# A change to a kernel

A Trainium2 kernel in raw Bass. Each change is traced through the code before it is run; then its result is given, and at the end why.

## The inputs

From the reference program:

~~~python
D_MODEL = 2048
BATCH = 1
SEQ = 256
DEPTH = 1
SSM_EXPAND = 2
D_INNER = SSM_EXPAND * D_MODEL
SSM_HEAD_DIM = 64
SSM_HEADS = D_INNER // SSM_HEAD_DIM
SSM_GROUPS = 8
SSM_STATE = 128
SSM_CONV = 4
SSM_CHUNK = 128
SSM_GN = SSM_GROUPS * SSM_STATE
SSM_CONV_DIM = D_INNER + 2 * SSM_GN
ATTN_HEADS = 32
ATTN_KV_HEADS = 4
ATTN_HEAD_DIM = 64
ATTN_GROUP = ATTN_HEADS // ATTN_KV_HEADS
ATTN_WIDTH = ATTN_HEADS * ATTN_HEAD_DIM
KV_WIDTH = ATTN_KV_HEADS * ATTN_HEAD_DIM
WINDOW = 128
N_BRANCH = 2
D_FF = 5632
FFN_CONV = 3
NORM_EPS = 1e-5
IN_SPLITS = (D_INNER, D_INNER + SSM_CONV_DIM, D_INNER + SSM_CONV_DIM + SSM_HEADS,
             D_INNER + SSM_CONV_DIM + SSM_HEADS + ATTN_WIDTH,
             D_INNER + SSM_CONV_DIM + SSM_HEADS + ATTN_WIDTH + KV_WIDTH,
             D_INNER + SSM_CONV_DIM + SSM_HEADS + ATTN_WIDTH + 2 * KV_WIDTH)
IN_PROJ_DIM = D_INNER + SSM_CONV_DIM + SSM_HEADS + ATTN_WIDTH + 2 * KV_WIDTH + N_BRANCH * D_MODEL
def setup_inputs(seed: int = 0) -> dict:
    key = jax.random.key(seed)
    ks = jax.random.split(key, 20)
    f32 = jnp.float32
    L = DEPTH
    def nrm(k, shape, scale):
        return jax.random.normal(k, shape, f32) * scale
    dt0 = jnp.exp(jax.random.uniform(ks[5], (L, SSM_HEADS), f32, np.log(1e-3), np.log(1e-1)))
    dt_bias = dt0 + jnp.log(-jnp.expm1(-dt0))
    return {
        'x': nrm(ks[0], (BATCH, SEQ, D_MODEL), 1.0),
        'attn_norm_w': 1.0 + nrm(ks[1], (L, D_MODEL), 0.02),
        'w_in': nrm(ks[2], (L, D_MODEL, IN_PROJ_DIM), D_MODEL ** -0.5),
        'ssm_conv_w': nrm(ks[3], (L, SSM_CONV, SSM_CONV_DIM), SSM_CONV ** -0.5),
        'ssm_conv_b': nrm(ks[4], (L, SSM_CONV_DIM), 0.02),
        'dt_bias': dt_bias,
        'a_log': jnp.log(jax.random.uniform(ks[6], (L, SSM_HEADS), f32, 1.0, 16.0)),
        'd_skip': 1.0 + nrm(ks[7], (L, SSM_HEADS), 0.02),
        'ssm_norm_w': 1.0 + nrm(ks[8], (L, D_INNER), 0.02),
        'attn_sinks': nrm(ks[9], (L, ATTN_HEADS), 0.5),
        'w_ssm_out': nrm(ks[10], (L, D_INNER, D_MODEL), D_INNER ** -0.5),
        'w_attn_out': nrm(ks[11], (L, ATTN_WIDTH, D_MODEL), ATTN_WIDTH ** -0.5),
        'w_o': nrm(ks[12], (L, D_MODEL, D_MODEL), D_MODEL ** -0.5),
        'ffn_norm_w': 1.0 + nrm(ks[13], (L, D_MODEL), 0.02),
        'w_ffn_in': nrm(ks[14], (L, D_MODEL, 2 * D_FF), D_MODEL ** -0.5),
        'ffn_conv_w': nrm(ks[15], (L, FFN_CONV, D_FF), FFN_CONV ** -0.5),
        'ffn_conv_b': nrm(ks[16], (L, D_FF), 0.02),
        'w_ffn_out': nrm(ks[17], (L, D_FF, D_MODEL), D_FF ** -0.5),
        'final_norm_w': 1.0 + nrm(ks[18], (D_MODEL,), 0.02),
    }
def setup_inputs(seed=0):
    import zlib
    import numpy as np
    out = dict(_drawn_inputs(seed))
    spreads = {}
    factors = {'attn_norm_w': 3.119,
     'ssm_conv_b': 3.874,
     'd_skip': 64.0,
     'ssm_norm_w': 5.382,
     'attn_sinks': 12.249,
     'ffn_norm_w': 3.886,
     'ffn_conv_b': 5.672,
     'final_norm_w': 8.07}
    for name, (base, spread) in spreads.items():
        noise = np.random.default_rng([zlib.crc32(name.encode()), seed]).standard_normal(out[name].shape)
        drawn = base * np.exp(spread * noise) if base else spread * noise
        out[name] = __import__('jax').numpy.asarray(drawn.astype(out[name].dtype))
    for name, factor in factors.items():
        out[name] = (out[name] * factor).astype(out[name].dtype)
    return out
~~~

## The kernel

This version passes the check below. Parts that the changes do not touch are left out, as marked.

~~~python
from contextlib import ExitStack
import concourse.bass as bass
from concourse import mybir
F32 = mybir.dt.float32
F32R = mybir.dt.float32r
ALU = mybir.AluOpType
ACT = mybir.ActivationFunctionType
AX = mybir.AxisListType
ds = bass.ds
P = 128
SEQ = 256
TT = SEQ // P
D = 2048
KD = D // P
DI = 4096
SH, HD = 64, 64
G, NS = 8, 128
HG = SH // G
GW = DI // G
# ... lines 20 to 22 left out
TAPS, FTAPS = 4, 3
EPS = 1e-5
BIG = 3.0e38
C_Z = 0
C_X = C_Z + DI
C_B = C_X + DI
C_C = C_B + G * NS
C_DT = C_C + G * NS
# ... lines 31 to 36 left out
W2 = 256
W5 = 512
U_DT = 0
U_KV = U_DT + 2
U_G, G_UN = U_KV + 8, 20
U_X, X_UN = U_G + G_UN * G, 16
U_Q, Q_UN = U_X + X_UN, 8
U_M, M_UN, M_IT = U_Q + Q_UN * (KVH - 1), 40, D // W5
U_O = U_M + M_UN * M_IT - 8
U_F, F_UN, F_IT = U_O + 32, 8, FF // W2
U_E, E_UN, E_IT = U_F + F_UN * F_IT, 2 * (FF // P) // 2, 2
UNITS = U_E + E_UN * E_IT
# ... lines 49 to 60 stand in the diff
_at = 0
for _n, _w in (("attn_norm", KD), ("ffn_norm", KD), ("conv_w", 48 * TAPS), ("conv_b", 48),
               ("ssm_norm", DI // P), ("ffn_conv_w", KF * FTAPS), ("ffn_conv_b", KF),
               ("dt_bias", 1), ("a_log", 1), ("d_skip", SH), ("sinks", AH)):
# ... lines 65 to 67 left out
def build(nc, x, params, w_in, w_ssm, w_attn, w_o, w_fi, w_fo, fnorm, out):
# ... lines 69 to 72 left out
    with ExitStack() as ctx:
        top = (nc.sbuf_base + 511) // 512 * 512
        end = nc.sbuf_usable_end
        def place(name, shape, at, dt=F32):
            size = 4
            for s in shape[1:]:
                size *= s
            assert at + size <= end, (name, at + size, end)
            return nc.alloc_sbuf_tensor_at(name, shape, dt, offset=at), (at + size + 31) // 32 * 32
# ... lines 82 to 87 left out
        ident, top = place("ident", [P, P], top)
# ... lines 89 to 93 left out
        rstd1, top = place("rstd1", [P, TT], top)
# ... lines 95 to 103 left out
        sgs, tail = place("sgs", [P, TT, W5], region + 112 * KB)
        sga, _ = place("sga", [P, TT, W5], tail)
# ... lines 106 to 119 left out
        dec, a = place("dec", [P, HG, 3, P], region + 32 * KB)
        cbm, a = place("cbm", [P, 3, P], a)
        ysum, a = place("ysum", [P, SEQ], a)
        act_rows, a = place("act_rows", [SH, SEQ], a)
# ... lines 124 to 130 stand in the diff
        assert a <= region + 80 * KB
        ysq, a = place("ysq", [P, 4, SEQ], region + 80 * KB)
        ktok, a = place("ktok", [P, TT, KVH, 2, HD], region + 80 * KB)
        dtw, a = place("dtw", [SH, 8, SEQ], a)
# ... lines 135 to 145 left out
        cum_rows = nc.dram_tensor("cum_rows", (G, HG * SEQ), F32, kind="Internal").ap()
# ... lines 147 to 154 left out
        sqo, a = place("sqo", [P, W5], a)
# ... lines 156 to 158 left out
        ps = ctx.enter_context(nc.psum_tensor("ps", [P, 8, 512], F32))
        A, B, M = 0, 2, 4
        def sem(name):
            return ctx.enter_context(nc.semaphore(name))
        raw_landed = [sem(f"raw_landed{i}") for i in range(SLOTS)]
        hi_ready, lo_ready, unit_used = sem("hi_ready"), sem("lo_ready"), sem("unit_used")
        pair_free = {A: sem("pair_a_free"), B: sem("pair_b_free")}
        x_landed = [[sem(f"x_landed{t}{j}") for j in range(2)] for t in range(TT)]
        h1_landed = [sem(f"h1_landed{t}") for t in range(TT)]
        par_landed, fw_landed = sem("par_landed"), sem("fw_landed")
        consts_ready, squares_done = sem("consts_ready"), sem("squares_done")
        mean_ready, rstd_ready = sem("mean_ready"), sem("rstd_ready")
        panel_added, rb_ready, rt_turned = sem("panel_added"), sem("rb_ready"), sem("rt_turned")
        norm_turned, uh_ready, u_ready = sem("norm_turned"), sem("uh_ready"), sem("u_ready")
        dt_abs, dt_exp, dt_done, dt_turned, dtt_ready = (sem("dt_abs"), sem("dt_exp"), sem("dt_done"),
                                                         sem("dt_turned"), sem("dtt_ready"))
        cum_done, acol_ready, cum_stored = sem("cum_done"), sem("acol_ready"), sem("cum_stored")
        k_turned, kdup_ready, k_cur, v_cur = sem("k_turned"), sem("kdup_ready"), sem("k_cur"), sem("v_cur")
        q_scaled = sem("q_scaled")
        scores_done, logits_done, max_ready = sem("scores_done"), sem("logits_done"), sem("max_ready")
# ... lines 179 to 185 stand in the diff
        y_summed, y_meaned, y_mean_ready, y_rstd = sem("y_summed"), sem("y_meaned"), sem("y_mean_ready"), sem("y_rstd")
        y_spread, y_rt, y_kept = sem("y_spread"), sem("y_rt"), sem("y_kept")
        ah_ready, al_ready = sem("ah_ready"), sem("al_ready")
        half_kept, cs_ready = sem("second_half_kept"), sem("cs_ready")
        sgs_ready, sga_ready = sem("sgs_ready"), sem("sga_ready")
        merged, m_turned, mh_ready, ml_ready = sem("merged"), sem("m_turned"), sem("mh_ready"), sem("ml_ready")
        gs_ready, fconv_first, fconv_done, gelu_ready = (
            sem("gs_ready"), sem("fconv_first"), sem("fconv_done"), sem("gelu_ready"))
        ht_ready, hh_ready, hl_ready = sem("ht_ready"), sem("hh_ready"), sem("hl_ready")
        tile0_done = sem("tile0_done")
        y_final, out_written = (sem("y_final_vector"), sem("y_final_scalar")), sem("out_written")
# ... lines 197 to 200 left out
        def _(sp):
# ... lines 202 to 210 left out
            def stream(s, d, name, k0, kt, c, w):
                load(s, d, wv[name][:, k0:k0 + kt, ds(c, w)], kt, w).then_inc(raw_landed[s % SLOTS], 16)
            def columns(s, d, name, c, k):
                for i in range(k // 4):
                    stream(s + i, d, name, 4 * i, 4, c, W2)
            def rows(s, d, name, c, k):
                for i in range(k // 2):
                    stream(s + i, d, name, 2 * i, 2, c, W5)
            for i in range(2):
# ... lines 220 to 222 left out
                stream(U_DT + i, 0, "in", 8 * i, 8, C_DT, P)
            rows(U_KV, 0, "in", C_K, KD)
            def group(g, d):
                for i in range(4):
# ... lines 227 to 235 stand in the diff
            group(0, 0)
            sp.wait_ge(acol_ready, 1)
            sp.dma_start(cum_rows.rearrange("g (h n) -> (g h) n", h=HG), act_rows[:]).then_inc(cum_stored, 16)
            group_end(0, 0)
            sp.wait_ge(cum_stored, 16)
            row_load(0)
            for g in range(1, G):
                group(g, g * G_UN)
                sp.wait_ge(rows_used, g)
                row_load(g)
                group_end(g, g * G_UN)
            columns(U_X, 0, "in", C_Q, KD)
            columns(U_X + 4, 0, "in", C_Q + W2, KD)
            rows(U_X + 8, 0, "in", C_GS, KD)
            with sp.Fori(1, KVH) as q:
                for j in range(2):
                    columns(U_Q + 4 * j, (q - 1) * Q_UN, "in", q * (2 * W2) + (C_Q + j * W2), KD)
            def merge_block(d, n):
                rows(U_M, d, "ssm", n, DI // P)
                rows(U_M + 16, d, "in", n + C_GA, KD)
                rows(U_M + 24, d, "attn", n, KD)
            with sp.Fori(0, M_IT - 1) as m:
                merge_block(m * M_UN, m * W5)
                rows(U_M + 32, m * M_UN, "in", m * W5 + (C_GS + W5), KD)
            merge_block((M_IT - 1) * M_UN, (M_IT - 1) * W5)
            rows(U_O, 0, "o", 0, KD)
# ... lines 262 to 264 left out
            for j in range(1, 4):
                rows(U_O + 8 * j, 0, "o", j * W5, KD)
            sp.dma_start(fw[:], fnorm.to_broadcast([P, D])).then_inc(fw_landed, 16)
            with sp.Fori(0, F_IT) as f:
                d = f * F_UN
                columns(U_F, d, "fi", f * W2, KD)
                columns(U_F + 4, d, "fi", f * W2 + FF, KD)
            with sp.Fori(0, E_IT) as e:
                for j in range(2):
                    rows(U_E + (KF // 2) * j, e * E_UN, "fo", e * (2 * W5) + j * W5, KF)
# ... lines 275 to 280 left out
        def _(po):
            po.memset(neghalf[:], -0.5)
            po.memset(inv_w[:], 1.0 / GW)
            po.memset(ident[:], 0.0)
# ... lines 285 to 291 left out
            po.affine_select(out=ident[:], in_=ident[:], compare_op=ALU.not_equal, fill=1.0,
# ... lines 293 to 322 left out
            def q_scaled_in(j, pair, n):
                po.wait_ge(pair_free[pair], n)
                q = qT[:, 2 * j:2 * j + 2, :]
                po.tensor_tensor(q, q, rt[:, None, :].to_broadcast([P, 2, SEQ]), ALU.mult).then_inc(q_scaled, 1)
# ... lines 327 to 342 left out
        def _(act):
            def hi_of(s, d):
                act.wait_ge(raw_landed[s % SLOTS], d * 4 + 16 * (s // SLOTS + 1))
                if s >= SLOTS:
                    act.wait_ge(unit_used, d + (s - SLOTS + 1))
                act.activation(hi[:, s % SLOTS, :], raw[:, s % SLOTS, :], ACT.Copy).then_inc(hi_ready, 1)
            def half_keep(pair, done):
                act.wait_ge(unit_used, done)
                act.activation(hb[:], ps[:, pair:pair + 2, SEQ:2 * SEQ], ACT.Copy).then_inc(half_kept, 1)
# ... lines 352 to 358 left out
            def norm_hi(name, base, panel):
                for k in range(4 * panel, 4 * panel + 4):
                    act.wait_ge(norm_turned, base + k + 1)
                    act.activation(uHL[:, k, 0, :], ps[:, M + k % 4, 0:SEQ], ACT.Identity,
                                   scale=pcol(name, k)).then_inc(uh_ready, 1)
# ... lines 364 to 372 left out
            act.wait_ge(unit_used, U_KV)
# ... lines 374 to 377 left out
            act.activation(dtw[:, 1, :], dtw[:, 1, :], ACT.Exp, scale=-1.0)
# ... lines 379 to 390 left out
            def att_turned(h, i):
                act.wait_ge(probs_turned, h * 4 + (i + 1))
                act.activation(pT[:, i % 2], ps[:, M + 2:M + 4, :].rearrange("p b n -> p (b n)")[:, 0:6 * P],
                               ACT.Copy).then_inc(pt_ready, 1)
            def att_keep(h, i):
                act.wait_ge(pv_done, h * 4 + (i + 1))
                act.activation(acts[:, ds(h * 4 + (NSM + i), 1), :].rearrange("p a n -> p (a n)"),
                               ps[:, M + 3, SEQ:2 * SEQ], ACT.Copy).then_inc(attn_out, 1)
            def att_side(h, u, older=True, newer=True):
                if u == 1 and older:
# ... lines 401 to 403 left out
                if u == 3:
                    if older:
# ... lines 406 to 409 left out
                if u == 5:
                    if older:
# ... lines 412 to 419 left out
            def conv_start(n, tiles):
                act.wait_ge(cs_ready, n)
                for i, (slot, ch) in enumerate(tiles):
                    act.activation(cv[:, slot, :], cs[:, i, :], ACT.Identity,
                                   scale=pcol("conv_w", ch * TAPS + (TAPS - 1)), bias=pcol("conv_b", ch)) \
                        .then_inc(conv_first, 1)
            def silu_conv(k):
                act.wait_ge(conv_done, k * 3 + 3)
# ... lines 428 to 435 stand in the diff
                for h in range(HG):
                    act.activation(dec[:, h, 2 * c, :], rows_b[:, h, c, :], ACT.Relu, scale=-1.0,
                                   bias=acol[:, c, ds(k * HG + h, 1)])
            def decays(k):
                act.drain()
                for c in (0, 2):
                    act.activation(dec[:, :, c, :], dec[:, :, c, :], ACT.Exp, scale=-1.0)
# ... lines 443 to 446 left out
                last.then_inc(decay_ready, 1)
            def rows_done(k):
                act.wait_ge(decay_ready, k + 1)
                act.sem_inc(rows_used, 1)
# ... lines 451 to 468 stand in the diff
                        conv_start(g * 3 + 2, ((0, g * 4), (1, g * 4 + 1)))
                    if u == 15:
                        conv_start(g * 3 + 3, ((2, g * 4 + 2), (3, g * 4 + 3)))
                    body(u)
            def ssd_side(k, u, at_squares=16):
                if u == 0:
                    drops(k, 0)
# ... lines 476 to 484 stand in the diff
                if u == 6:
                    rows_done(k)
                if u == at_squares:
                    y_squares(k)
            def keys_side(u):
                if u == 2:
                    act.wait_ge(unit_used, U_G)
                    act.wait_ge(rb_ready, 1)
                    for t in range(TT):
                        for i in range(2):
                            act.activation(ktok[:, t, :, i, :],
                                           ps[:, B + t, 0:KVH * HD].rearrange("p (h d) -> p h d", h=KVH), ACT.Copy, scale=rstd1[:, t:t + 1])
                        last = act.activation(vtok[:, t, :], ps[:, B + t, KVH * HD:2 * KVH * HD], ACT.Copy,
                                              scale=rstd1[:, t:t + 1])
                    last.then_inc(pair_free[B], 1)
                if u == 5:
                    act.wait_ge(k_turned, 1)
                    act.activation(kdup[:].rearrange("p (a h) n -> p a (h n)", a=2), ps[:, M + 2:M + 4, :],
                                   ACT.Copy, scale=HD ** -0.5).then_inc(kdup_ready, 1)
                if u == 13:
# ... lines 505 to 516 stand in the diff
                    act.activation(dst[:, t, :], ps[:, pair + t, :], ACT.Sigmoid,
# ... lines 518 to 528 stand in the diff
                    half_keep(B, U_X + 8)
                ssd_side(G - 1, u, 13)
            def q_second(h):
                act.wait_ge(pair_free[A], h + J_Q)
                half_keep(B, h * Q_UN + U_Q)
            def q_block(h, body, older=True):
                for u in range(Q_UN):
                    hi_of(U_Q + u, h * Q_UN)
                    if u == 2 and older:
                        q_second(h)
                    if u == 6:
                        act.wait_ge(pair_free[B], h + J_Q)
                        half_keep(A, h * Q_UN + (U_Q + 4))
                    body(u)
            def first_head(u):
                if u == 0:
                    gate(sgs, A, U_X + X_UN, sgs_ready)
                if u == 7:
                    act.wait_ge(y_kept, G)
                att_side(0, u, older=False)
            q_block(0, first_head, older=False)
# ... lines 550 to 554 left out
            with act.Fori(1, KVH - 1) as h:
# ... lines 556 to 565 left out
            for u in range(M_UN):
# ... lines 567 to 571 left out
                elif u < 11:
# ... lines 573 to 575 left out
                elif u == 11:
# ... lines 577 to 579 left out
                elif u < 14:
# ... lines 581 to 583 left out
            with act.Fori(1, M_IT - 1) as m:
# ... lines 585 to 588 left out
            def merged_hi(i):
                act.wait_ge(m_turned, i + 1)
                act.activation(mH[:, 4 * i:4 * i + 4, :], ps[:, M:M + 4, 0:SEQ],
# ... lines 592 to 621 left out
            def gate_start(f):
                act.wait_ge(gs_ready, f + 1)
                for i in range(2):
                    act.activation(gv[:, i, :], gs[:, i, :], ACT.Identity,
                                   scale=pcol("ffn_conv_w", f * (2 * FTAPS) + (i * FTAPS + FTAPS - 1)),
# ... lines 627 to 633 left out
            def gate_half(f):
                act.wait_ge(pair_free[B], f + J_OB)
                half_keep(A, f * F_UN + (U_F + 4))
            def value_half(f):
                act.wait_ge(pair_free[A], f + (J_OA + 1))
# ... lines 639 to 674 left out
            for t in range(TT):
                act.wait_ge(panel_added, 8 + t)
                act.drain()
                act.activation(sqo[:], h1[:, t, 3 * W5:D], ACT.Square, accum_out=ss[:, t, 3:4]).then_inc(squares_done, 1)
                act.wait_ge(rstd_ready, 3 + t)
                act.activation(yw[:, t, OUT_COLS[1]], yw[:, t, OUT_COLS[1]], ACT.Copy,
                               scale=rstd[:, t:t + 1]).then_inc(y_final[1], 1)
        @block.vector
        def _(ve):
# ... lines 684 to 687 left out
            def mean(n, t0=0, t1=TT):
                ve.tensor_reduce(ssum[:, t0:t1, None], ss[:, t0:t1, 0:n], op=ALU.add, axis=AX.X)
                ve.drain()
                ve.tensor_scalar(ssum[:, t0:t1], ssum[:, t0:t1], 1.0 / D, EPS, ALU.mult, ALU.add).then_inc(mean_ready, 1)
# ... lines 692 to 708 left out
            def halves(dst, pair, n):
                ve.wait_ge(half_kept, n)
                ve.tensor_tensor(dst, ps[:, pair:pair + 2, 0:SEQ], hb[:], ALU.add).then_inc(pair_free[pair], 1)
            def scaled(dst, pair, n):
                halves(dst, pair, n)
                ve.drain()
                return ve.tensor_tensor(dst, dst, rt[:, None, :].to_broadcast([P, 2, SEQ]), ALU.mult)
# ... lines 716 to 726 left out
            ve.tensor_tensor(W(0), ps[0:SH, A, 0:SEQ], hb[0:SH, 0], ALU.add).then_inc(pair_free[A], 1)
# ... lines 728 to 753 left out
            def dt_end():
                ve.scalar_tensor_tensor(out=W(5), in0=W(5), scalar=1.0, in1=W(3), op0=ALU.add, op1=ALU.mult)
                ve.drain()
                ve.scalar_tensor_tensor(out=W(0), in0=W(5), scalar=2.0, in1=W(2), op0=ALU.mult, op1=ALU.add)
                ve.drain()
                ve.tensor_scalar(W(6), W(0), dtw[:, 7, 0:1], -1.0, ALU.mult, ALU.mult).then_inc(dt_done, 1)
# ... lines 760 to 762 left out
            def dt_side(u):
# ... lines 764 to 771 left out
                if u == 8:
                    ve.wait_ge(dt_turned, 1)
                    ve.tensor_copy(dtt[:].rearrange("p a c n -> p (a c n)"), ps[:, M, 0:2 * TT * SH]).then_inc(dtt_ready, 1)
# ... lines 775 to 781 left out
            def att_logits(h, i):
                S = stat[:, i]
                ve.wait_ge(scores_done, h * 4 + (i + 1))
                for j in range(2):
                    last = ve.scalar_tensor_tensor(out=lg[:, i, j, :], in0=dist[:],
                                                   scalar=nslope[:, ds(h * HK + (2 * i + j), 1)],
                                                   in1=ps[:, M + j, 0:3 * P], op0=ALU.mult, op1=ALU.add)
# ... lines 789 to 797 left out
                ve.tensor_scalar(S[:, 1, :], S[:, 4, :], -1.0, None, ALU.mult)
                ve.tensor_tensor(pairs(S[:, 2, :]), sink, pairs(S[:, 4, :]), ALU.subtract).then_inc(max_ready, 1)
            def att_probs(h, i):
# ... lines 801 to 807 left out
                ve.tensor_tensor(lg[:, i, :, 0:P], lg[:, i, :, 0:P], r[:, :, 0:1].to_broadcast([P, 2, P]), ALU.mult)
                ve.tensor_tensor(lg[:, i, :, P:3 * P], lg[:, i, :, P:3 * P], r[:, :, 1:2].to_broadcast([P, 2, 2 * P]),
                                 ALU.mult).then_inc(probs_ready, 1)
            def att_first(h, u, older=True):
                if u in (0, 2) and older:
# ... lines 813 to 815 left out
            def att_side(h, u, older=True):
                if u == 0 and older:
# ... lines 818 to 820 left out
            def conv_scaled(pair, n):
                scaled(cs[:], pair, n).then_inc(cs_ready, 1)
            def conv_rest(n0, tiles):
                ve.wait_ge(conv_first, n0 + 2)
                for tap in range(TAPS - 1):
                    sh = TAPS - 1 - tap
                    for i, (slot, ch) in enumerate(tiles):
                        last = ve.scalar_tensor_tensor(out=cv[:, slot, sh:SEQ], in0=cs[:, i, 0:SEQ - sh],
                                                       scalar=pcol("conv_w", ch * TAPS + tap), in1=cv[:, slot, sh:SEQ],
                                                       op0=ALU.mult, op1=ALU.add)
# ... lines 831 to 845 stand in the diff
                        conv_rest(g * 6 + 2, ((0, g * 4), (1, g * 4 + 1)))
# ... lines 847 to 854 stand in the diff
                return t[:, :, None].to_broadcast([P, HG, HD])
            def ssd_inputs(k):
                ve.wait_ge(x_turned, k + 1)
                ve.tensor_tensor(cbm[:].rearrange("p a n -> p (a n)"), ps[:, M, 0:3 * P],
                                 masks[:].rearrange("p a n -> p (a n)"), ALU.mult)
                for c in range(TT):
                    ve.tensor_tensor(heads(xd[:, c, :]), heads(ps[:, M + 1 + c, :]), bc(dtt[:, 0, c, ds(k * HG, HG)]),
                                     ALU.mult)
            def ssd_blocks(k, half):
# ... lines 864 to 867 left out
                ve.tensor_tensor(d, d, m, ALU.mult).then_inc(g_ready, 1)
            def ssd_skip(k):
                ve.wait_ge(y_done, k + 1)
                for i in range(4):
                    o = (i % 2) * SEQ
                    last = ve.scalar_tensor_tensor(out=y[:, i, :], in0=sv[:, i, :], scalar=dch[:, ds(k * 4 + i, 1)],
# ... lines 874 to 881 stand in the diff
                    .then_inc(y_summed, 1)
            def ssd_mean(k):
                ve.wait_ge(y_meaned, k + 1)
                ve.tensor_scalar(ssum[:], ps[:, M + 3, SEQ:SEQ + TT], EPS, None, ALU.add).then_inc(y_mean_ready, 1)
# ... lines 886 to 888 left out
            def ssd_scale(k):
                ve.wait_ge(y_rt, k + 1)
                for i in range(4):
                    last = ve.scalar_tensor_tensor(out=acts[:, ds(k * 4 + i, 1), :].rearrange("p a n -> p (a n)"),
                                                   in0=y[:, i, :], scalar=pcol("ssm_norm", k * 4 + i),
                                                   in1=ps[:, M + 3, 0:SEQ], op0=ALU.mult, op1=ALU.mult)
                last.then_inc(y_kept, 1)
            STEPS = dict(inputs=5, low=8, high=9, skip=12, gate=13, sum=17, mean=19)
            def ssd_side(k, u, at=STEPS, older=True):
                if u == 0 and older:
                    ssd_spread(k - 1)
                if u == 3 and older:
                    ssd_scale(k - 1)
                if u == at["inputs"]:
                    ve.drain()
                    ssd_inputs(k)
                    ve.drain()
                if u == at["low"]:
                    ssd_blocks(k, 0)
                if u == at["high"]:
                    ssd_blocks(k, 1)
                if u == at["skip"]:
                    ssd_skip(k)
                    ve.drain()
                if u == at["gate"]:
                    ssd_gate(k)
                if u == at["sum"]:
# ... lines 916 to 932 stand in the diff
                if u == 10:
                    halves(qT[:, 2:4, :], B, H_X + 2)
            ssd_spread(G - 1)
            def q_first(h, u):
# ... lines 937 to 946 left out
            for u in range(Q_UN):
                att_first(0, u, older=False)
                lo_of(U_Q + u, 0)
                if u == 1:
                    ssd_scale(G - 1)
                q_first(0, u)
                att_side(0, u, older=False)
            with ve.Fori(1, KVH - 1) as h:
# ... lines 955 to 963 left out
            def merge_ssm(m, d, u):
                if u == 18:
                    ve.wait_ge(unit_used, d + (U_M + 16))
                    ve.wait_ge(sgs_ready, m * TT + TT)
                    ve.tensor_tensor(mraw[:, :, ds(m * W5, W5)], ps[:, A:A + 2, :], sgs[:], ALU.mult) \
                        .then_inc(pair_free[A], 1)
            def merge_attn(m, done):
                ve.wait_ge(unit_used, done)
                ve.wait_ge(sga_ready, m * TT + TT)
                ve.tensor_tensor(sga[:], ps[:, A:A + 2, :], sga[:], ALU.mult).then_inc(pair_free[A], 1)
                ve.drain()
                ve.tensor_tensor(mraw[:, :, ds(m * W5, W5)], mraw[:, :, ds(m * W5, W5)], sga[:], ALU.add) \
                    .then_inc(merged, 1)
            for u in range(M_UN):
                if u < 8:
                    att_first(KVH - 1, u)
                elif u == 8:
                    att_probs(KVH - 1, 2)
                elif u == 10:
# ... lines 983 to 987 left out
                elif u == 8:
# ... lines 989 to 996 left out
            with ve.Fori(1, M_IT - 1) as m:
# ... lines 998 to 1002 left out
            def merged_lo(i):
                ve.wait_ge(mh_ready, i + 1)
                ve.tensor_tensor(mL[:, 4 * i:4 * i + 4, :], ps[:, M:M + 4, 0:SEQ],
# ... lines 1006 to 1018 left out
            def add_panel(done, pair, j):
                ve.wait_ge(unit_used, done)
                cols = slice(j * W5, (j + 1) * W5)
                ve.tensor_tensor(h1[:, :, cols], h1[:, :, cols], ps[:, pair:pair + 2, :], ALU.add).then_inc(panel_added, 1)
# ... lines 1023 to 1041 left out
            def gate_scaled(f):
                scaled(gs[:], A, f * 2 + (H_F + 1)).then_inc(gs_ready, 1)
# ... lines 1044 to 1054 left out
            def h_of(f):
# ... lines 1056 to 1058 left out
                ve.tensor_tensor(ht[:], ht[:], gv[:], ALU.mult).then_inc(ht_ready, 1)
# ... lines 1060 to 1103 left out
            for t in range(TT):
                if t == 0:
                    ve.wait_ge(tile0_done, 1)
                else:
                    ve.wait_ge(unit_used, UNITS)
# ... lines 1109 to 1114 left out
                ve.tensor_scalar(yw[:, t, OUT_COLS[0]], yw[:, t, OUT_COLS[0]], rstd[:, t:t + 1], None,
                                 ALU.mult).then_inc(y_final[0], 1)
        @block.tensor
        def _(pe):
# ... lines 1119 to 1122 left out
            def columns(s, d, pair, k, kt0, kt, w=W2, before=None, after=None):
                pe.wait_ge(lo_ready, d + (s + 1))
                sl = s % SLOTS
                v = [t[:, sl, :].rearrange("p (k n) -> p k n", n=w) for t in (hi, lo)]
                for i in range(kt):
                    kk = kt0 + i
                    if before:
                        before(kk)
                    for c in range(w // P):
                        w_hi, w_lo = [t[:, i, c * P:(c + 1) * P] for t in v]
                        pe.matmul(ps[:, pair + c, :], w_hi, uHL[:, kk].rearrange("p a n -> p (a n)"),
                                  start=kk == 0, stop=False)
                        last = pe.matmul(ps[:, pair + c, 0:SEQ], w_lo, uHL[:, kk, 0, :], start=False, stop=kk == k - 1)
                    if i == kt - 1:
                        last.then_inc(unit_used, 1)
                    if after:
                        after(kk)
            def rows(s, d, pair, xs, k, kt0, tiles=range(TT)):
                pe.wait_ge(lo_ready, d + (s + 1))
                sl = s % SLOTS
                v = [t[:, sl, :].rearrange("p (k n) -> p k n", n=W5) for t in (hi, lo)]
                for i in range(2):
                    kk = kt0 + i
                    for t in tiles:
                        last = passes(ps[:, pair + t, :], [a[:, kk, t * P:(t + 1) * P] for a in xs],
                                      [w[:, i, :] for w in v], kk == 0, kk == k - 1)
                if TT - 1 in tiles:
                    last.then_inc(unit_used, 1)
                return last
            def job(pair, n):
                pe.wait_ge(pair_free[pair], n)
            U = (uHL[:, :, 0, :], uHL[:, :, 1, :])
# ... lines 1155 to 1181 left out
            for i in range(2):
                columns(U_DT + i, 0, A, KD, 8 * i, 8, w=P, before=lambda kk: pe.wait_ge(u_ready, kk + 1),
                        after=lambda kk: turn_first(kk + 4))
# ... lines 1185 to 1195 left out
            def turn_keys():
                pe.wait_ge(pair_free[B], 1)
                for h in range(KVH):
                    for t in range(TT):
                        o = (h % 2) * SEQ + t * P
                        src = ktok[:, t, h].rearrange("p a d -> p (a d)")
                        last = pe.transpose(ps[:, M + 2 + h // 2, o:o + P], src, ident[:])
                last.then_inc(k_turned, 1)
            def cumulate():
                pe.wait_ge(dtt_ready, 1)
                ad = [dtt[:, 1, c, :] for c in range(TT)]
                for i, (w, c) in enumerate(((triu, 0), (triu, 1), (strict[:], 0))):
                    pe.matmul(ps[:, M + 1, i * SH:(i + 1) * SH], w, ad[c], start=True, stop=True)
                for c in range(TT):
                    last = pe.matmul(ps[0:SH, M + 1, SEQ + c * P:SEQ + (c + 1) * P], ad[c], triu, start=True, stop=True)
                last.then_inc(cum_done, 1)
            def first_head(h):
                return isinstance(h, int) and h == 0
            def scores(h, i):
# ... lines 1215 to 1220 left out
                for blk, cols, keys in ((0, slice(0, P), slice(0, P)), (1, slice(P, 3 * P), slice(0, SEQ))):
                    for j in range(2):
                        r = slice(j * HD, j * HD + HD)
                        last = pe.matmul(ps[:, M + j, cols], qT[r, i, blk * P:(blk + 1) * P], kcur[r, keys],
                                         start=True, stop=True)
                last.then_inc(scores_done, 1)
            def turn_probs(h, i):
# ... lines 1228 to 1230 left out
                else:
                    pe.wait_ge(y_kept, G)
                for j in range(2):
                    for c in range(3):
                        o = (3 * j + c) * P
                        last = pe.transpose(ps[:, M + 2 + o // 512, o % 512:o % 512 + P],
                                            lg[:, i, j, c * P:(c + 1) * P], ident[:])
                last.then_inc(probs_turned, 1)
            def values(h, i):
# ... lines 1240 to 1242 left out
                for j in range(2):
                    r = slice(j * HD, j * HD + HD)
                    p = pT[:, i % 2, j * 3 * P:(j + 1) * 3 * P]
                    pe.matmul(ps[r, M + 3, SEQ:2 * SEQ], vcur[:, 0, :], p[:, 0:SEQ], start=True, stop=False)
                    last = pe.matmul(ps[r, M + 3, SEQ + P:2 * SEQ], vcur[:, 1, :], p[:, SEQ:3 * P], start=False, stop=True)
                last.then_inc(pv_done, 1)
            def att_before(h, u, older=True):
                if u == 0:
                    if older:
                        values(h - 1, 2)
                    scores(h, 0)
                if u == 1 and older:
                    turn_probs(h - 1, 3)
                if u == 2:
                    if older:
# ... lines 1258 to 1267 left out
                    values(h, 1)
                    scores(h, 3)
                if u == 7:
                    turn_probs(h, 2)
# ... lines 1272 to 1278 stand in the diff
                    for i in range(4):
                        last = pe.transpose(ps[:, M + 1 + c, i * P:(i + 1) * P], sv[:, i, c * P:(c + 1) * P], ident[:])
                last.then_inc(x_turned, 1)
            def y_of(k):
                for i in range(4):
                    if i % 2 == 0:
                        pe.wait_ge(g_ready, k * 2 + (1 + i // 2))
                    for j in range(2):
                        h, r = 2 * i + j, slice(j * HD, (j + 1) * HD)
                        out, c = ps[r, M + 1 + i // 2, (i % 2) * SEQ:(i % 2 + 1) * SEQ], slice(h * HD, (h + 1) * HD)
# ... lines 1289 to 1294 stand in the diff
                    last = pe.matmul(ps[:, M + 3, SEQ + t:SEQ + t + 1], ysum[:, t * P:(t + 1) * P], inv_w[:, 0:1],
                                     start=True, stop=True)
                last.then_inc(y_meaned, 1)
            def turn_root(k):
                pe.wait_ge(y_spread, k + 1)
                for t in range(TT):
                    last = pe.transpose(ps[:, M + 3, t * P:(t + 1) * P], rb[:, t, :], ident[:])
                last.then_inc(y_rt, 1)
            def ssd_after(k, u, older=True, at=(2, 9, 16)):
                if u == 0 and older:
                    turn_root(k - 1)
                if u == at[0]:
# ... lines 1307 to 1312 stand in the diff
                if u == 1:
                    turn_keys()
                if u == 5:
# ... lines 1316 to 1340 stand in the diff
                columns(s + u, d, pair, KD, 4 * u, 4)
            def eighth(s, d, u, pair, xs=U, k=KD):
                rows(s + u, d, pair, xs, k, 2 * u)
            for u in range(X_UN):
                if u < 8:
                    quarter(U_X + u - u % 4, 0, u % 4, (A, B)[u // 4], J_X)
                else:
                    if u == 8:
                        job(A, J_X + 1)
                    eighth(U_X + 8, 0, u - 8, A)
                ssd_after(G - 1, u, at=(2, 8, 13))
                if u == X_UN - 1:
                    turn_root(G - 1)
            for u in range(Q_UN):
                att_before(0, u, older=False)
# ... lines 1356 to 1358 left out
            with pe.Fori(1, KVH - 1) as h:
# ... lines 1360 to 1363 left out
            def merge(d, m, u, first=False):
                if u == 0:
                    job(A, m * 2 + J_M)
                if u == 16 and first:
                    job(B, J_M)
                elif u == 16:
                    pe.wait_ge(sgs_ready, m * TT + TT)
                if u == 24:
                    job(A, m * 2 + (J_M + 1))
# ... lines 1373 to 1376 left out
                elif u < 24:
                    eighth(U_M + 16, d, u - 16, B)
                elif u < 32:
# ... lines 1380 to 1382 left out
            for u in range(M_UN):
                if u < 16:
                    if u < 8:
                        att_before(KVH - 1, u)
                    elif u == 8:
                        values(KVH - 1, 2)
                    elif u == 10:
                        turn_probs(KVH - 1, 3)
                    elif u == 11:
                        values(KVH - 1, 3)
                    pe.wait_ge(al_ready, u // 2 + 1)
                elif 24 <= u < 32:
                    pe.wait_ge(al_ready, (u - 24) // 2 + 9)
                merge(0, 0, u, first=True)
            with pe.Fori(1, M_IT - 1) as m:
                for u in range(M_UN):
                    merge(m * M_UN, m, u)
            def turn_merged(i):
# ... lines 1401 to 1403 left out
                for k in range(4 * i, 4 * i + 4):
                    for t in range(TT):
                        last = pe.transpose(ps[:, M + k % 4, t * P:(t + 1) * P], mraw[:, t, k * P:(k + 1) * P], ident[:])
# ... lines 1407 to 1492 left out
~~~

## The check

Each version is built for the chip and then run in the instruction-level simulator with its race detector on. The run must end, and the outputs must be finite and agree with the reference within bounds. A version can fail by a data race, a semaphore race, a deadlock, NaN or inf, wrong values, a read of memory that it has not written, or a refusal by the build. The simulator fills memory that was never written with NaN and refuses most reads of bytes that still belong to an earlier tile. The race detector takes semaphore waits and drains, with what follows from them, as order. Queue order serves between TensorE's matmuls and transposes, except in the row-tile case below; on another engine it does not order a compute instruction's write after an earlier compute instruction's read, whatever the distance. It also counts as data races, when nothing orders them, two engines on one PSUM bank and 32-partition quadrant, reads included; two matmuls from different row tiles of one tiling mode into one bank and quadrant; and two Pool instructions in which different Q7 cores both read or both write the same 16 partitions, the cores being counted from each operand's start partition. A wait on an engine's compute instruction covers its earlier compute instructions. Most reads of SBUF or PSUM bytes last written under another tensor's name are refused, padding included.

## Change 1, to the kernel above

~~~diff
--- before.py
+++ after.py
@@ -49,12 +49,12 @@
 KF = FF // P
 OUT_COLS = slice(0, 5 * D // 8), slice(5 * D // 8, D)
 J_G = 1
-J_X = J_G + 5 * G // 2
+J_X = J_G + 2 * G
 J_Q = J_X + 1
 J_M = J_Q + KVH - 1
 J_OA, J_OB = J_M + 2 * M_IT, J_M
 H_G = 1
-H_X = H_G + 5 * G
+H_X = H_G + 3 * G
 H_Q = H_X + 2
 H_F = H_Q + 2 * (KVH - 1)
 PC = {}
@@ -124,7 +124,7 @@
         assert a <= region + 48 * KB
         cv, a = place("cv", [P, 6, SEQ], region + 48 * KB)
         sv, a = place("sv", [P, 6, SEQ], a)
-        szb, a = place("szb", [P, 4, SEQ], a)
+        szb, a = place("szb", [P, TT, GW], a)
         xd, a = place("xd", [P, TT, GW], a)
         rows_b, a = place("rows_b", [P, HG, TT, P], a)
         y, a = place("y", [P, 4, SEQ], a)
@@ -179,7 +179,7 @@
         exps_done, probs_ready, probs_turned, pt_ready = (sem("exps_done"), sem("probs_ready"),
                                                           sem("probs_turned"), sem("pt_ready"))
         pv_done, attn_out = sem("pv_done"), sem("attn_out")
-        sv_ready, z_scaled, rows_landed, rows_used = sem("sv_ready"), sem("z_scaled"), sem("rows_landed"), sem("rows_used")
+        sv_ready, z_turned, rows_landed, rows_used = sem("sv_ready"), sem("z_turned"), sem("rows_landed"), sem("rows_used")
         conv_first, conv_done, sz_ready = sem("conv_first"), sem("conv_done"), sem("sz_ready")
         decay_ready, x_turned, g_ready = sem("decay_ready"), sem("x_turned"), sem("g_ready")
         y_done, y_skipped, y_gated, y_squared = sem("y_done"), sem("y_skipped"), sem("y_gated"), sem("y_squared")
@@ -227,9 +227,12 @@
                     stream(U_G + i, d, "in", 8 * (i % 2), 8, g * NS + (C_B, C_C)[i // 2], P)
                 columns(U_G + 4, d, "in", g * GW + C_X, KD)
                 columns(U_G + 8, d, "in", g * GW + (C_X + W2), KD)
-                columns(U_G + 12, d, "in", g * GW + C_Z, KD)
+                half_rows(g, d, 0)
+            def half_rows(g, d, j):
+                for i in range(4 * j, 4 * j + 4):
+                    stream(U_G + 12 + i, d, "in", 2 * i, 2, g * GW + C_Z, W5)
             def group_end(g, d):
-                columns(U_G + 16, d, "in", g * GW + (C_Z + W2), KD)
+                half_rows(g, d, 1)
             def row_load(g):
                 sp.dma_start(rows_b[:].rearrange("p h c n -> p (h c n)"),
                              cum_rows[g:g + 1, :].to_broadcast([P, HG * SEQ])).then_inc(rows_landed, 16)
@@ -428,8 +431,11 @@
                 act.activation(sv[:].rearrange("p a n -> p (a n)"), cv[:].rearrange("p a n -> p (a n)"),
                                ACT.Silu).then_inc(sv_ready, 1)
             def silu_gate(k):
-                act.wait_ge(z_scaled, k * 2 + 2)
-                act.activation(szb[:], szb[:], ACT.Silu).then_inc(sz_ready, 1)
+                act.wait_ge(unit_used, k * G_UN + (U_G + G_UN))
+                for t in range(TT):
+                    last = act.activation(szb[:, t, :], ps[:, B + t, :], ACT.Silu, scale=rstd1[:, t:t + 1])
+                last.then_inc(pair_free[B], 1)
+                last = act.sem_inc(sz_ready, 1)
             def drops(k, c):
                 if c == 0:
                     act.wait_ge(rows_landed, k * 16 + 16)
@@ -451,18 +457,17 @@
             def y_squares(k):
                 act.wait_ge(y_gated, k + 1)
                 act.activation(ysq[:], y[:], ACT.Square).then_inc(y_squared, 1)
-            def group(g, odd, it, body):
-                def release(q):
-                    act.wait_ge(pair_free[(A, B)[(5 * odd + q) % 2]], it * 5 + ((5 * odd + q) // 2 + J_G + 1))
-                def second(q, done):
-                    release(q - 1)
-                    half_keep((A, B)[(5 * odd + q) % 2], done)
+            def group(g, body):
                 for u in range(G_UN):
                     hi_of(U_G + u, g * G_UN)
-                    if u == 2 and not (isinstance(g, int) and g == 0):
-                        second(-1, g * G_UN + U_G)
-                    if u in (6, 10, 14, 18):
-                        second(u // 4 - 1, g * G_UN + (U_G + u // 4 * 4))
+                    if u == 6:
+                        half_keep(A, g * G_UN + (U_G + 4))
+                    if u == 10:
+                        act.wait_ge(pair_free[A], g * 2 + (J_G + 1))
+                        half_keep(B, g * G_UN + (U_G + 8))
+                    if u == 14:
+                        act.wait_ge(pair_free[B], g * 2 + (J_G + 1))
+                        half_keep(A, g * G_UN + (U_G + 12))
                     if u == 7:
                         conv_start(g * 3 + 1, ((4, g + 32), (5, g + 40)))
                     if u == 11:
@@ -476,9 +481,8 @@
                 if u == 1:
                     drops(k, 1)
                 if u == 2:
+                    silu_gate(k)
                     silu_conv(k)
-                if u == 4:
-                    silu_gate(k)
                 if u == 5:
                     decays(k)
                     cross_decays(k)
@@ -505,12 +509,9 @@
                     act.wait_ge(cum_done, 1)
                     act.activation(acol[:].rearrange("p a n -> p (a n)"), ps[:, M + 1, 0:3 * SH], ACT.Copy)
                     act.activation(act_rows[:], ps[0:SH, M + 1, SEQ:2 * SEQ], ACT.Copy).then_inc(acol_ready, 1)
-            group(0, 0, 0, keys_side)
-            group(1, 1, 0, lambda u: ssd_side(0, u))
-            with act.Fori(1, G // 2) as it:
-                for odd in range(2):
-                    g = it * 2 + odd
-                    group(g, odd, it, lambda u: ssd_side(g - 1, u))
+            group(0, keys_side)
+            with act.Fori(1, G) as g:
+                group(g, lambda u: ssd_side(g - 1, u))
             def gate(dst, pair, done, ready):
                 act.wait_ge(unit_used, done)
                 for t in range(TT):
@@ -518,11 +519,7 @@
                                    scale=rstd1[:, t:t + 1]).then_inc(ready, 1)
             for u in range(X_UN):
                 hi_of(U_X + u, 0)
-                if u == 2:
-                    act.wait_ge(pair_free[A], J_X)
-                    half_keep(B, U_X)
                 if u == 6:
-                    act.wait_ge(pair_free[B], J_X)
                     half_keep(A, U_X + 4)
                 if u == 10:
                     act.wait_ge(pair_free[A], J_X + 1)
@@ -831,15 +828,11 @@
                         if tap == TAPS - 2 and i == 1:
                             last.then_inc(conv_done, 1)
                     ve.drain()
-            def gate_scaled_z(g, odd, it, j):
-                scaled(szb[:, 2 * j:2 * j + 2, :], (A, B)[(5 * odd + 3 + j) % 2], g * 5 + (H_G + 4 + j)).then_inc(z_scaled, 1)
-            def group(g, odd, it, body):
+            def group(g, body):
                 for u in range(G_UN):
                     lo_of(U_G + u, g * G_UN)
-                    if u == 2 and not (isinstance(g, int) and g == 0):
-                        gate_scaled_z(g - 1, 1 - odd, it, 1)
                     if u in (6, 10, 14):
-                        conv_scaled((A, B)[(5 * odd + u // 4 - 1) % 2], g * 5 + (H_G + u // 4))
+                        conv_scaled(B if u == 10 else A, g * 3 + (H_G + u // 4))
                     if u == 7:
                         conv_rest(g * 6, ((4, g + 32), (5, g + 40)))
                     if u == 11:
@@ -847,8 +840,6 @@
                     if u == 15:
                         conv_rest(g * 6 + 4, ((2, g * 4 + 2), (3, g * 4 + 3)))
                     body(u)
-                    if u == 18:
-                        gate_scaled_z(g, odd, it, 0)
             def heads(t):
                 return t.rearrange("p (h d) -> p h d", h=HG)
             def bc(t):
@@ -874,8 +865,11 @@
                                                    in1=ps[:, M + 1 + i // 2, o:o + SEQ], op0=ALU.mult, op1=ALU.add)
                 last.then_inc(y_skipped, 1)
             def ssd_gate(k):
-                ve.wait_ge(sz_ready, k + 1)
-                ve.tensor_tensor(y[:], y[:], szb[:], ALU.mult).then_inc(y_gated, 1)
+                ve.wait_ge(z_turned, k + 1)
+                for i in range(2):
+                    out = y[:, 2 * i:2 * i + 2, :].rearrange("p a n -> p (a n)")
+                    last = ve.tensor_tensor(out, ps[:, (M, M + 3)[i], :], out, ALU.mult)
+                last.then_inc(y_gated, 1)
             def ssd_sum(k):
                 ve.wait_ge(y_squared, k + 1)
                 ve.tensor_reduce(ysum[:, :, None], ysq[:].rearrange("p i n -> p n i"), op=ALU.add, axis=AX.X) \
@@ -916,17 +910,13 @@
                     ssd_sum(k)
                 if u == at["mean"]:
                     ssd_mean(k)
-            group(0, 0, 0, dt_side)
-            group(1, 1, 0, lambda u: ssd_side(0, u, older=False))
-            with ve.Fori(1, G // 2) as it:
-                for odd in range(2):
-                    g = it * 2 + odd
-                    group(g, odd, it, lambda u: ssd_side(g - 1, u))
+            group(0, dt_side)
+            group(1, lambda u: ssd_side(0, u, older=False))
+            with ve.Fori(2, G) as g:
+                group(g, lambda u: ssd_side(g - 1, u))
             LAST_STEPS = dict(inputs=5, low=7, high=8, skip=11, gate=12, sum=13, mean=15)
             for u in range(X_UN):
                 lo_of(U_X + u, 0)
-                if u == 2:
-                    gate_scaled_z(G - 1, 1, 0, 1)
                 ssd_side(G - 1, u, LAST_STEPS)
                 if u == 6:
                     halves(qT[:, 0:2, :], A, H_X + 1)
@@ -1272,7 +1262,7 @@
             def turn_x(k, first=False):
                 pe.wait_ge(sv_ready, k + 1)
                 if not first:
-                    pe.wait_ge(y_skipped, k)
+                    pe.wait_ge(y_gated, k)
                 pe.matmul(ps[:, M, 0:2 * P], sv[:, 4, 0:P], sv[:, 5, :], start=True, stop=True)
                 pe.matmul(ps[:, M, 2 * P:3 * P], sv[:, 4, P:SEQ], sv[:, 5, P:SEQ], start=True, stop=True)
                 for c in range(TT):
@@ -1289,6 +1279,13 @@
                         pe.matmul(out, xd[:, 0, c], dec[:, h, 0:2, :].rearrange("p c n -> p (c n)"), start=True, stop=False)
                         last = pe.matmul(out[:, P:SEQ], xd[:, 1, c], dec[:, h, 2, :], start=False, stop=True)
                 last.then_inc(y_done, 1)
+            def turn_z(k):
+                pe.wait_ge(sz_ready, k + 1)
+                for i in range(4):
+                    for t in range(TT):
+                        o = (i % 2) * SEQ + t * P
+                        last = pe.transpose(ps[:, (M, M + 3)[i // 2], o:o + P], szb[:, t, i * P:(i + 1) * P], ident[:])
+                last.then_inc(z_turned, 1)
             def mean_y(k):
                 pe.wait_ge(y_summed, k + 1)
                 for t in range(TT):
@@ -1307,6 +1304,7 @@
                     turn_x(k, not older)
                 if u == at[1]:
                     y_of(k)
+                    turn_z(k)
                 if u == at[2]:
                     mean_y(k)
             def keys_after(u):
@@ -1316,25 +1314,29 @@
                     turn_dt()
                 if u == 9:
                     cumulate()
-            def group(g, odd, it, after):
+            def group(g, after):
                 for u in range(G_UN):
-                    q = 5 * odd + u // 4
-                    pair = (A, B)[q % 2]
-                    if u % 4 == 0:
-                        job(pair, it * 5 + (q // 2 + J_G))
+                    if u == 0:
+                        job(A, g * 2 + J_G)
+                    if u == 4:
+                        job(B, g * 2 + J_G)
+                    if u == 8:
+                        job(A, g * 2 + (J_G + 1))
+                    if u == 12:
+                        job(B, g * 2 + (J_G + 1))
                     if u < 4:
-                        columns(U_G + u, g * G_UN, pair + u // 2, KD, 8 * (u % 2), 8, w=P)
+                        columns(U_G + u, g * G_UN, A + u // 2, KD, 8 * (u % 2), 8, w=P)
+                    elif u < 12:
+                        columns(U_G + u, g * G_UN, (A, B, A)[u // 4], KD, 4 * (u % 4), 4)
                     else:
-                        columns(U_G + u, g * G_UN, pair, KD, 4 * (u % 4), 4)
+                        rows(U_G + u, g * G_UN, B, U, KD, 2 * (u - 12))
                     after(u)
-            group(0, 0, 0, keys_after)
+            group(0, keys_after)
             pe.wait_ge(kdup_ready, 1)
             pe.wait_ge(acol_ready, 1)
-            group(1, 1, 0, lambda u: ssd_after(0, u, older=False))
-            with pe.Fori(1, G // 2) as it:
-                for odd in range(2):
-                    g = it * 2 + odd
-                    group(g, odd, it, lambda u: ssd_after(g - 1, u))
+            group(1, lambda u: ssd_after(0, u, older=False))
+            with pe.Fori(2, G) as g:
+                group(g, lambda u: ssd_after(g - 1, u))
             def quarter(s, d, u, pair, n):
                 if u == 0:
                     job(pair, n)
~~~

### Trace

1. Hunks, in order.
 - Constants: J_X = 1+2*8 = 17, H_X = 1+3*8 = 25.
 - `szb` becomes [P, 2, 512], the same 4 KiB as [P, 4, 256].
 - `z_scaled` is replaced by `z_turned`.
 - SP: the z weights stream as `W5` row units, 12..15 in `group` and 16..19 in `group_end`.
 - ACT: `silu_gate` reads PSUM pair B, scales by `rstd1`, writes `szb`, frees B and raises `sz_ready`. It moves to u=2. `group` loses `release`/`second`. The X loop loses its u=2 half_keep and a wait at u=6.
 - VE: `gate_scaled_z` goes; `ssd_gate` reads banks M and M+3 (4 and 7).
 - PE: `turn_x` waits `y_gated`; `turn_z` is new; `group` assigns jobs A, B, A, B.

2. Weight stream. `stream(U_G + 12 + i, d, "in", 2 * i, 2, ..., W5)` gives i=0..7, k-tiles 0..15, and 2*512 = 1024 elements per slot, equal to 4*256. PE runs `rows(U_G + u, g * G_UN, B, U, KD, 2 * (u - 12))`, k-tiles 0,1 at u=12 and 14,15 at u=19. `start` falls at kk=0, `stop` at kk=15. Each unit increments `unit_used` once, so 20 per group holds. Banks 2 and 3 receive tokens t=0,1 by 512 channels, and `rstd1[:, t:t+1]` is per token, as in `keys_side`. The layout is right.

3. half_kept counts. One precedes group 0. Group g adds three, at u=6, 10, 14. VE waits `g * 3 + (H_G + u // 4)`: g=0 gives 2,3,4; g=4 gives 14,15,16; g=7 gives 23,24,25. X waits 26 and 27, against keeps at u=6 and u=10. The counts agree with H_Q = 27.

4. pair_free[A]. It is 1 before group 0 and gains two per group from `conv_scaled` at u=6 and u=14. PE waits 2g+1 at u=0 and 2g+2 at u=8. For g=7 these are 15 and 16, and the end value is 17 = J_X. X then raises it to 18, which `job(A, J_X + 1)` awaits. Each target is the full number of increments then possible, since a later release needs later PE units.

5. pair_free[B]. The keys copy gives 1. Group g's `conv_scaled` at u=10 gives 2g+2, and `silu_gate(g)` in the next group gives 2g+3. PE waits 2g+1 at u=4 and 2g+2 at u=12: g=1 gives 3 and 4; g=7 gives 15 and 16. X's `job(B, 17)` includes `silu_gate(7)`. ACT and VE both increment, but `silu_gate(g)` first waits `unit_used` for all of group g, whose unit 12 already needed the VE increment. No wait can be met by the wrong one.

6. Is `hb` overwritten at u=6, where the release wait went away? The last VE read is the u=14 `conv_scaled(A)` of group g-1. ACT waits `unit_used` >= g*20+U_G+4, and PE passed `job(A, 2g+1)` before those units, which that read's instruction released. Group 0 has value 1 from the dt read, and X has `job(A, 17)`. At u=10 ACT waits A at 2g+2, at u=14 B at 2g+2. All reuse of `hb` is ordered.

7. Is `sz_ready` premature? `last.then_inc(pair_free[B], 1)` is followed by a bare `act.sem_inc(sz_ready, 1)`, with no drain or wait, unlike `rows_done`. The Trainium skill's PSUM page says that an increment on a sequencer-only instruction is no completion signal, so this semaphore alone does not protect `szb`. `turn_z(k)` runs on PE at u=9 of group k+1, though, and PE passed `job(B, 2(k+1)+1)` at u=4. Step 5 shows that this value includes the increment attached to the second Silu activation, covering the first too. For k=7, `quarter` calls `job(B, 17)` at u=4 and `turn_z` follows at u=8. The data order exists on every trip.

8. Is `szb` rewritten while PE reads it? `silu_gate(k)` waits for unit 19 of group k; `turn_z(k-1)` stood at u=9 of that group. The wait covers it. Reads under this name always follow the two activations that write all 1024 elements.

9. Bank M. `turn_x(k)` writes it and `ssd_inputs(k)` reads it at VE u=5. `turn_z(k)` follows `y_of(k)`, which waits `g_ready`, from VE steps 8 and 9. `ssd_gate(k)` waits `z_turned`; the next `turn_x` waits `y_gated` >= k+1, and that also covers the earlier `ssd_skip` reads of banks 5 and 6. In group 0, `dtt_ready` covers the dt read of M.

10. Bank M+3. `ssd_scale(k-1)` reads it at VE u=3, before `g_ready`. `kdup_ready` covers the key copy. `mean_y(k)` writes columns 256 and 257 after `y_summed`, behind `y_squared` and `y_gated`, so the gate read has ended. `turn_root(k)` waits `y_spread`, later in VE order. At the end `turn_root(7)` precedes `att_before(0, 0)`, so the head's scores in M follow the gate read too.

11. Values and operand rules in the gate. `turn_z` puts channel block i of token tile t at bank (M, M+3)[i//2], column (i%2)*256 + t*128. `ssd_gate` multiplies y[2i:2i+2], 512 columns, by that bank: matching order. It has one PSUM input, an SBUF output, and at u=12 a `ve.drain()` precedes u=13. In X the steps are 11 and 12.

12. Deadlock? ACT at u=2 of group g waits for unit 19 of group g-1, whose hi and lo copies were issued earlier. PE needs B only at u=4. PE at u=9 awaits `sz_ready` from ACT u=2 and `g_ready` from VE u=8, 9, whose weights need no PE unit beyond u=9. VE's gate at u=13 needs PE u=9. `row_load(g)` needs `rows_used` from ACT u=6, and units to 15 are already streamed. No cycle appears.

13. Waits lost with the removed blocks. `silu_conv(k)` overwrites `sv` after `conv_done` k*3+3, from VE u=15, past `ssd_skip(k-1)` at u=12; `unit_used` covers the PE reads. `y` is rewritten at u=12, with the drain at u=5 after `ssd_scale` at u=3. `cv` is rewritten at ACT u=7 after the drain in `decays` at u=5. Lines 886 to 888 are left out and the diff leaves them alone.

14. Weighing. The riskiest new access is the transpose of `szb` behind the bare `sem_inc`; PE's earlier `job(B, ...)` at u=4 orders it in every group and in X. Counts, banks and layout agree throughout. The forecast is a pass, with residual risk in left-out lines.

Verdict before the run: it passes the check (chance of passing: 85 in 100).

### Result

The version passed the check. It also gave the right result on a Trainium2 chip.

## Why change 1 passed

A near version deadlocked:

~~~text
DeadlockException: Deadlock detected!
simulate(): machine quiescent with 45 timeline(s) still parked — deadlock:
  core 0 I-1529: parked on SemWait { wait: SyncWait { sync_type: semaphore, id: 165, ant_name: Some("y_mean_ready"), wait_mode: sem_ge_reg, wait_value: None, wait_reg: Some("Pool_tmp_1526") }, receive_overhead_ns: 35 }
  core 0 I-163: parked on SemWait { wait: SyncWait { sync_type: semaphore, id: 133, ant_name: Some("acol_ready"), wait_mode: sem_ge_imm, wait_value: Some(1), wait_reg: None }, receive_overhead_ns: 0 }
[cut]
~~~

From that version to this one:

~~~diff
--- before.py
+++ after.py
@@ -228,6 +228,10 @@
                 columns(U_G + 4, d, "in", g * GW + C_X, KD)
                 columns(U_G + 8, d, "in", g * GW + (C_X + W2), KD)
+                half_rows(g, d, 0)
+            def half_rows(g, d, j):
+                for i in range(4 * j, 4 * j + 4):
+                    stream(U_G + 12 + i, d, "in", 2 * i, 2, g * GW + C_Z, W5)
             def group_end(g, d):
-                rows(U_G + 12, d, "in", g * GW + C_Z, KD)
+                half_rows(g, d, 1)
             def row_load(g):
                 sp.dma_start(rows_b[:].rearrange("p h c n -> p (h c n)"),
~~~

The place most easily broken is the feed of group 0. SP runs `group(0, 0)`, then `sp.wait_ge(acol_ready, 1)`, and only afterwards `group_end(0, 0)`. ACT raises `acol_ready` in `keys_side` at u=13, and `body(u)` comes after `hi_of(U_G + u, g * G_UN)`, which waits for that unit's `raw_landed`. Units 12 and 13 must therefore be streamed before SP's wait. `half_rows(g, d, 0)` inside `group` does this, issuing units 12 to 15; `half_rows(g, d, 1)` leaves only 16 to 19 for `group_end`.

The near version put all eight z row units in `group_end`. ACT then stops at unit 12, never reaches u=13, and SP never issues unit 12: a cycle. The message shows one instruction parked on `acol_ready` with value 1, likely SP's, since PE's wait for it comes only after group 0. The `y_mean_ready` wait is likely downstream, on work that never starts. Later groups would have been fed even there, since `rows_used` rises at ACT u=6; not run.

The old kernel was protected by `columns(U_G + 12, ...)` in `group`, which sent the same four units early. The rule comes from the code: a wait may not stand before loads that its own increment needs.

The trace in hindsight. The forecast was right. Step 12 is the deciding one, but only in part: it closes the `rows_used` wait with "units to 15 are already streamed", yet never traces `sp.wait_ge(acol_ready, 1)` in group 0, where `acol_ready` needs ACT u=13 and so units 12 and 13. The fact it uses also closes that wait, and step 1 placed units 12 to 15 in `group`. The simulator pass supports the bank and buffer orders of steps 6 to 10. On the bare `sem_inc` of step 7, the chip's right result shows no harm in that run; the order through `job(B, ...)` rests on the code. Step 13 leaves lines 886 to 888 unseen.

To carry over. When weight units move between loads issued before and after a queue's wait, find the step at which the awaited semaphore is raised, first group included, and check that every unit that step consumes is issued before the wait.
